# A change to a kernel

A Trainium2 kernel in raw Bass. Each change is traced through the code before it is run; then its result is given, and at the end why.

## The inputs

From the reference program:

~~~python
D_MODEL = 1024
BATCH = 1
SEQ = 512
DEPTH = 2
N_MIXERS = 4
RMS_EPS = 1e-6
LN_EPS = 1e-5
SSD_EXPAND = 2
SSD_D_INNER = SSD_EXPAND * D_MODEL
SSD_HEAD_DIM = 64
SSD_N_HEADS = SSD_D_INNER // SSD_HEAD_DIM
SSD_N_GROUPS = 8
SSD_HEADS_PER_GROUP = SSD_N_HEADS // SSD_N_GROUPS
SSD_D_STATE = 128
SSD_CONV = 4
SSD_CHUNK = 128
SSD_BC_DIM = SSD_N_GROUPS * SSD_D_STATE
SSD_CONV_DIM = SSD_D_INNER + 2 * SSD_BC_DIM
SSD_IN_DIM = SSD_D_INNER + SSD_CONV_DIM + SSD_N_HEADS
CONF_WIDTH = D_MODEL
CONF_KERNEL = 31
LRU_WIDTH = 1280
LRU_BLOCK = 256
LRU_N_BLOCKS = LRU_WIDTH // LRU_BLOCK
LRU_CONV = 4
LRU_C = 8.0
SGU_CHUNK = 128
SGU_FFN = 4 * D_MODEL
SGU_HALF = SGU_FFN // 2
SGU_GROUPS = 8
SGU_GROUP_DIM = SGU_HALF // SGU_GROUPS
FFN_HIDDEN = 2816
FFN_CONV = 3
_first_inputs = first_inputs
_narrow_inputs = first_inputs
DEPTH_2 = 1
MEM_LEN = 256
MLA_HEADS = 8
QK_NOPE = 64
QK_ROPE = 32
V_HEAD = 64
Q_LORA = 256
KV_LORA = 256
ROPE_THETA = 10000.0
Q_BLOCK = 128
S5_GROUP_CH = 16
def setup_inputs(seed=0):
    out = dict(first_inputs(seed))
    for name, value in second_inputs(seed + 1).items():
        if name != "x":
            out[name + "_2"] = value
    return out
def setup_inputs(seed=0):
    import zlib
    import numpy as np
    out = dict(_drawn_inputs(seed))
    spreads = {}
    factors = {}
    for name, (base, spread) in spreads.items():
        noise = np.random.default_rng([zlib.crc32(name.encode()), seed]).standard_normal(out[name].shape)
        drawn = base * np.exp(spread * noise) if base else spread * noise
        out[name] = __import__('jax').numpy.asarray(drawn.astype(out[name].dtype))
    for name, factor in factors.items():
        out[name] = (out[name] * factor).astype(out[name].dtype)
    return out
~~~

## The kernel

This version passes the check below. Parts that the changes do not touch are left out, as marked.

~~~python
from contextlib import ExitStack
import numpy as np
import concourse.bass as bass
from concourse import mybir
F32 = mybir.dt.float32
F32R = mybir.dt.float32r
BF16 = mybir.dt.bfloat16
I32 = mybir.dt.int32
ALU = mybir.AluOpType
ACT = mybir.ActivationFunctionType
AX = mybir.AxisListType
P = 128
T = 512
D = 1024
NK = D // P
TC = T // P
NSLOT = 2
NBANK = 4
SLOT = 8 * 512
# ... lines 20 to 30 left out
class Count:
# ... lines 32 to 38 left out
    def enter(self, i, per):
        self.s0, self.per, self.dyn = self.s, per, i * per
    def leave(self, n):
        assert self.s - self.s0 == self.per, (self.s - self.s0, self.per)
        self.s, self.dyn = self.s0 + n * self.per, 0
def at(ap, i):
    return ap[:, i, :] if isinstance(i, int) else ap[:, bass.ds(i, 1), :].squeeze(1)
def col(ap, i):
    return ap[:, i:i + 1] if isinstance(i, int) else ap[:, bass.ds(i, 1)]
# ... lines 48 to 51 left out
        self.rows, self.base, self.n = [], {}, 0
    def add(self, name, ap):
        n = ap.shape[0]
        self.base[name] = self.n
# ... lines 56 to 80 left out
def build(nc, A, out):
    ctx = ExitStack()
    with ctx:
        def sb(name, shape, dt=F32):
            return ctx.enter_context(nc.sbuf_tensor(name, shape, dt))
        def sb2(name, shape):
            with nc.sbuf_tensor(name + "_r", shape, F32R) as r:
                pass
            return sb(name, shape), r
        def sem(name):
            return ctx.enter_context(nc.semaphore(name))
# ... lines 92 to 110 left out
        ident = sb("ident", [P, P])
        ones = sb("ones", [P, P])
        tri = sb("tri", [P, P])
# ... lines 114 to 127 stand in the diff
            n = int(np.prod(shape))
            if dt == BF16:
                n = (n + 1) // 2
            a = top[0]
            top[0] += n
            assert top[0] <= ARENA, (top[0], ARENA)
            ap = arena[:, a:a + n]
            if dt != F32:
                ap = ap.bitcast(dt)
            if len(shape) == 2:
                ap = ap.rearrange("p (a b) -> p a b", b=shape[1])
            elif len(shape) == 3:
                ap = ap.rearrange("p (a b c) -> p a b c", b=shape[1], c=shape[2])
            return ap
        def carve_r(*shape):
            a = top[0]
            ap = carve(*shape)
            r = arena_r[:, a:top[0]]
            return ap, r if len(shape) == 1 else r.rearrange("p (a b) -> p a b", b=shape[1])
# ... lines 147 to 150 left out
        tp = [ctx.enter_context(nc.psum_tensor(f"tp{i}", [P, T], F32)) for i in range(NBANK)]
        mp = [ctx.enter_context(nc.psum_tensor(f"mp{i}", [P, T], F32)) for i in range(4)]
# ... lines 153 to 177 left out
        top[0] = 0
# ... lines 179 to 203 left out
        top[0] = ARENA - NSLOT * SLOT
        flat = lambda b: b[:].rearrange("p a b -> p (a b)")
# ... lines 206 to 209 left out
        top[0] = NBANK * T + 16 * T
        yhi = carve_r(16, T)
        top[0] = NBANK * T
        y_lo = carve_r(16, T)
        top[0] = NBANK * T
# ... lines 215 to 217 left out
        top[0] = NBANK * T
        ff_lo = carve_r(FFN_TILES, T)
        top[0] = NBANK * T
# ... lines 221 to 226 left out
        top[0] = NBANK * T
# ... lines 228 to 243 left out
        top[0] = second_top
# ... lines 245 to 260 left out
        top[0] = second_top
# ... lines 262 to 284 left out
        top[0] = ARENA - 4 * T
        us_hi, us_lo = carve_r(4, T), (us, us_r)
        top[0] = ARENA - NK * T
        gm_hi, gm_lo = carve_r(NK, T), (gm, gm_r)
        top[0] = NBANK * T
        memk = carve(2, D)
# ... lines 291 to 296 left out
        vx = carve(2, T)
        ox = carve(4, T)
# ... lines 299 to 326 stand in the diff
        rtmp = carve(TC * NE)
        m8 = carve(TC * 8, 8)
        gsc = carve(TC, 8)
        gmask = carve(TC, 8)
        gpair = carve(TC * 8, 8)
        geq = carve(TC * 8, 8)
# ... lines 333 to 340 stand in the diff
        ssil = [carve(T) for _ in range(2)]
        zrow = carve(D)
        top[0] = 0
        fin = [carve(D) for _ in range(4)]
        g3 = carve(D)
        b3 = carve(D)
# ... lines 347 to 349 left out
        top[0] = 0
        xtab = nc.dram_tensor("xtab", (NTOK + P, D), F32).ap()
        ytab = nc.dram_tensor("ytab", (NTOK + P, D), F32).ap()
        ALPHA = float(2.0 ** 0.25)
        MLA_SCALE = float(96 ** -0.5)
        X_SCALE = float(128 ** -0.5)
        att = [{k: sem(f"{n}_{k}") for k in ("scores", "masked", "exped", "normed", "turned", "evac", "pv", "out")}
# ... lines 357 to 361 left out
        sin_ready = sem("sin_ready")
        head_q = sem("head_q")
# ... lines 364 to 386 stand in the diff
        fin_in = sem("fin_in")
        fin_ready = sem("fin_ready")
        var_ready, rs_ready = sem("var_ready"), sem("rs_ready")
        wait_taken = sem("wait_taken")
        moe_row = sem("moe_row")
        moe_again = sem("moe_again")
        block = ctx.enter_context(nc.Block())
        GPER = {"pe": 13, "act": 15, "dve": 20}
        core = {e: sem(f"ssd_core_{e}") for e in GPER}
# ... lines 396 to 408 left out
        def _(sp):
# ... lines 410 to 481 left out
            def ffn(layer):
                up, down = A["f_up_w"][layer], A["f_down_w"][layer]
# ... lines 484 to 538 left out
            for two in range(2):
                half = slice(64 * two, 64 * two + 64)
                ld = A["s5_log_dt_2"][0].rearrange("(j two) -> two j", two=2)
                sp.dma_start(ldt[half, :], ld[two, :].partition_broadcast(64), allow_slow_non_contiguous=True).then_inc(in3, 16)
                for dst, name in ((bre, "s5_b_re_2"), (bim, "s5_b_im_2")):
                    v = A[name][0].rearrange("(j two) p h -> two p j h", two=2)
                    sp.dma_start(dst[half, :, :], v[two]).then_inc(in3, 16)
# ... lines 546 to 563 left out
            for e in done:
                sp.wait_ge(done[e], 36)
# ... lines 566 to 602 stand in the diff
                sp.wait_ge(done[e], 40)
            sp.dma_start(g3, A["ln3_g_2"][0].partition_broadcast(P)).then_inc(fin_in, 16)
# ... lines 605 to 613 left out
        def _(pool):
            ph = Count()
            chain = Count()
            def link(ins):
                chain.inc()
                ins.then_inc(pool_chain, 1)
                pool.wait_ge(pool_chain, chain.v)
            def select(m, op, base, step, ch):
                link(nc.gpsimd.memset(m[:], 0.0 if op == ALU.not_equal else 1.0))
                link(nc.gpsimd.affine_select(out=m[:], in_=m[:], compare_op=op, fill=1.0 if op == ALU.not_equal else 0.0,
                                             base=base, pattern=[[step, P]], channel_multiplier=ch))
# ... lines 625 to 635 left out
            nc.gpsimd.iota(iot, pattern=[[1, T]], base=0, channel_multiplier=0, allow_small_or_imprecise_dtypes=True)
            for _ in range(24, 37):
                phase_end(pool, "pool", ph)
            G = nc.gpsimd
# ... lines 640 to 647 stand in the diff
            for n in range(2 * TC):
                before = TOK_TILES + 2 * n if n < TC else RES_TILES + 2 * (n - TC)
# ... lines 650 to 653 left out
                G.dma_start(tab[c * P:(c + 1) * P, :], tokb[n % 2]).then_inc(tok_out, 16)
            pool.wait_ge(tok_out, 16 * (2 + 2 * TC))
            phase_end(pool, "pool", ph)
            phase_end(pool, "pool", ph)
# ... lines 658 to 663 stand in the diff
                pool.nop().then_inc(wait_taken, 1)
# ... lines 665 to 696 stand in the diff
            with pool.Else():
                pool.nop()
# ... lines 699 to 701 left out
        def _(pe):
# ... lines 703 to 850 left out
            pe.nop().then_inc(core["pe"], GPER["pe"])
# ... lines 852 to 937 left out
            def attention(s, n_items, per_head, blocks, q, k, v, o, probs, turned, before):
                for n in range(n_items + 3):
                    if n < n_items:
# ... lines 941 to 944 left out
                        nc.tensor.matmul(mp[n % 2][:, 0:nb * P], q(n), k(n, nb), start=True, stop=True).then_inc(s["scores"], 1)
                    m = n - 2
                    if 0 <= m < n_items:
# ... lines 948 to 952 left out
                        ins.then_inc(s["turned"], 1)
# ... lines 954 to 1040 left out
            ins.then_inc(rt["logits"], 1)
# ... lines 1042 to 1057 left out
            for c in range(TC):
                ins = nc.tensor.matmul(mp[2][:, 0:NE], ones[:], mask[:, c * NE:(c + 1) * NE], start=c == 0, stop=c == TC - 1)
            ins.then_inc(rt["pos"], 1)
            phase_end(pe, "pe", ph)
            def pos(x):
                return None if isinstance(x, int) and x <= 0 else x
            def wait(s, x):
                if pos(x) is not None:
                    pe.wait_ge(s, x)
            def m_idx(e, n, b):
# ... lines 1068 to 1127 stand in the diff
                with pe.Fori(0, 3) as bb:
                    with pe.Fori(0, NE) as e:
# ... lines 1130 to 1138 stand in the diff
            phase_end(pe, "pe", ph)
        @block.scalar
        def _(act):
# ... lines 1142 to 1145 left out
            chain = Count()
            def link(ins):
                chain.inc()
                ins.then_inc(act_chain, 1)
                act.wait_ge(act_chain, chain.v)
            def take(dst, func=ACT.Copy, bias=None, lo=0, hi=P, n=T, scale=1.0):
# ... lines 1152 to 1154 left out
                nc.scalar.activation(dst, b[lo:hi, 0:n], func, scale=scale, **kw).then_inc(tile_evac, 1)
# ... lines 1156 to 1162 left out
            def split_half(r, hi, a, b):
                nc.scalar.activation(hi[r][1][:, a:b], wring[r][:, a:b], ACT.Copy).then_inc(whi_ready, 1)
# ... lines 1165 to 1173 left out
            def split_x(x, hi, ks):
                for kk in ks:
                    nc.scalar.activation(hi[1][:, kk, :], x[0][:, kk, :], ACT.Copy).then_inc(xhi_ready, 1)
            def split_both(hi, k, n, x, xhi):
                r = slot_in()
                half = -(-k // 2)
# ... lines 1180 to 1203 left out
            def ssd_rows(g, js):
                for j in js:
                    nc.scalar.activation(acsm[j % 2][0:HEADS, :], acsT[0:HEADS, :], ACT.Copy,
                                         scale=col(ident[0:HEADS, :], 4 * g + j)).then_inc(core["act"], 1)
            def ssd_group(g, b, feed):
# ... lines 1209 to 1211 left out
                for ct in range(2):
# ... lines 1213 to 1215 left out
                    nc.scalar.activation(dst, src, ACT.Copy).then_inc(core["act"], 1)
                act.wait_ge(core["pe"], pe0 + 3)
                nc.scalar.activation(btk, mp[2][:].rearrange("p (c n) -> p c n", n=P), ACT.Copy).then_inc(core["act"], 1)
# ... lines 1219 to 1256 left out
            act.nop().then_inc(core["act"], GPER["act"])
            act.nop().then_inc(silu_ready, NBANK)
# ... lines 1259 to 1368 left out
            def head_take(h):
# ... lines 1370 to 1378 left out
                nc.scalar.activation(kh[b][64:96, :], kro[64:96, :], ACT.Copy).then_inc(sin_ready, 1)
            def attention(s, n_items, blocks, scale, probs, turned, nmx, rsm, after):
                for n in range(n_items + 2):
# ... lines 1382 to 1388 left out
                    if m >= 0:
                        act.wait_ge(s["turned"], m + 1)
# ... lines 1391 to 1404 left out
            act.nop().then_inc(s5_a, 1)
# ... lines 1406 to 1465 left out
            phase_end(act, "act", ph)
            layer_norm(NK, xc, uT, hT, ACT.Identity, lambda kk: pc("ln2_b", kk))
# ... lines 1468 to 1473 stand in the diff
                        if n >= 2 and half == 0:
                            act.wait_ge(tok_out, 16 * (n - 1 + 2))
                        take(tokb[n % 2][:, 512 * half:512 * half + 512])
# ... lines 1477 to 1485 left out
            phase_end(act, "act", ph)
            phase_end(act, "act", ph)
# ... lines 1488 to 1537 stand in the diff
            for c in range(TC):
                act.wait_ge(var_ready, c + 1)
# ... lines 1540 to 1542 left out
        def _(dve):
            ph = Count()
            chain = Count()
# ... lines 1546 to 1548 left out
            def link(ins):
                chain.inc()
                ins.then_inc(dve_chain, 1)
                dve.wait_ge(dve_chain, chain.v)
            slots = Count(8)
            nw, nx = Count(), Count()
            def split_half(r, hi, a, b):
                dve.wait_ge(whi_ready, nw.v + 1)
                V.tensor_tensor(wlo[r][:, a:b], wring[r][:, a:b], hi[r][1][:, a:b].bitcast(F32), ALU.subtract).then_inc(wlo_ready, 1)
# ... lines 1558 to 1563 left out
            def split_x(x, hi, ks):
                for kk in ks:
                    dve.wait_ge(xhi_ready, nx.v + 1)
                    V.tensor_tensor(x[1][:, kk, :], x[0][:, kk, :], hi[1][:, kk, :].bitcast(F32), ALU.subtract).then_inc(xlo_ready, 1)
                    nx.inc()
            def split_both(hi, k, n, x, xhi):
                r = slots.s % NSLOT
                slots.inc()
                half = -(-k // 2)
# ... lines 1573 to 1583 left out
            def layer_norm(k, src, centred, gain, n=T):
# ... lines 1585 to 1587 left out
                for kk in range(k):
                    V.tensor_tensor(centred[:, kk, :], src[:, kk, :], rinv[:, 0:n], ALU.subtract).then_inc(xc_ready, 1)
# ... lines 1590 to 1619 left out
            def ssd_group(g, b, feed):
# ... lines 1621 to 1623 left out
                V.tensor_tensor(cbm, m3, tri[:].unsqueeze(1).broadcast_to([P, TC, P]), ALU.mult).then_inc(core["dve"], 1)
# ... lines 1625 to 1664 left out
            dve.nop().then_inc(conv_ready, NBANK)
# ... lines 1666 to 1691 left out
            V.tensor_tensor(dend, mp[2][:, 0:P], acs, ALU.subtract).then_inc(dend_ready, 1)
# ... lines 1693 to 1695 left out
            dve.nop().then_inc(core["dve"], GPER["dve"])
# ... lines 1697 to 1724 left out
            def ffn(layer):
# ... lines 1726 to 1728 left out
                def pair(p, b):
# ... lines 1730 to 1739 left out
                    V.tensor_tensor(at(ffa, p), sgate[b % 2][:], acc[(2 * b + 1) % NBANK][:], ALU.mult).then_inc(glu_ready, 1)
# ... lines 1741 to 1758 left out
            dve.nop().then_inc(glu_ready, 2)
# ... lines 1760 to 1765 left out
            for j0 in range(0, NK, 2):
# ... lines 1767 to 1773 left out
                for t in range(CONF_TAPS):
                    for j in pair:
# ... lines 1776 to 1779 left out
                        else:
                            dve.wait_ge(dve_chain, chain.v - 1)
# ... lines 1782 to 1837 left out
            def attention(s, n_items, per_head, blocks, causal, scale, probs, mx, nmx, rsm, rrc, out_tile, after):
                for n in range(n_items + 1):
                    if n < n_items:
                        nb = blocks(n)
                        dve.wait_ge(s["scores"], n + 1)
                        if n >= 3:
                            dve.wait_ge(s["turned"], n - 2)
# ... lines 1845 to 1907 left out
            for dst, a, b, op in ((bda, bre, bim, ALU.subtract), (bdb, bim, bre, ALU.add)):
                link(V.tensor_tensor(btmp, b, wide(11), ALU.mult))
                link(V.tensor_tensor(y5.rearrange("p (a b) -> p a b", b=32)[:, :, 0:16], a, wide(10), ALU.mult))
                for two in range(2):
                    half = slice(64 * two, 64 * two + 64)
# ... lines 1913 to 1921 left out
            def phases(j):
# ... lines 1923 to 1929 left out
                for n, (dst, shift) in enumerate(dsts):
                    ins = V.tensor_tensor(dst, wtb[n], dst, ALU.subtract).then_inc(s5_ph, 1)
# ... lines 1932 to 1971 left out
            for m in range(NK):
# ... lines 1973 to 1980 left out
                dve.nop().then_inc(conv_ready, 1)
# ... lines 1982 to 2008 left out
            dve.wait_ge(rt["scores"], 1)
# ... lines 2010 to 2030 left out
            link(V.tensor_tensor(e8(sel), e8(sel), gm_flat.unsqueeze(2).broadcast_to([P, TC * 8, 8]), ALU.mult))
            link(V.tensor_tensor(e8(sel), e8(sel), gflat.unsqueeze(2).broadcast_to([P, TC * 8, 8]), ALU.add))
# ... lines 2033 to 2035 left out
            for c in range(TC):
                ins = V.match_replace(rtmp[:, c * NE:(c + 1) * NE], m8[:, c, :], sel[:, c * NE:(c + 1) * NE], -3e38)
            link(ins)
            link(V.tensor_tensor(mask, rtmp, sel, ALU.not_equal))
            link(V.tensor_tensor(rtmp, scr, mask, ALU.mult))
# ... lines 2041 to 2047 stand in the diff
                tiles.inc()
# ... lines 2049 to 2053 left out
                dve.nop().then_inc(conv_ready, 1)
                dve.nop().then_inc(glu_ready, 1)
            for m in range(NK):
                dve.wait_ge(tile_evac, tiles.v + 1)
                r = raw[tiles.s % NBANK][:, PAD:PAD + T]
                V.scalar_tensor_tensor(sq[:, m, :], hT[:, m, :], ALPHA, r, ALU.mult, ALU.add).then_inc(conv_ready, 1)
                tiles.inc()
                nconv.inc()
# ... lines 2062 to 2067 stand in the diff
            link(V.tensor_scalar(pflat, pflat, -1.0, None, ALU.add))
            link(V.tensor_reduce(cntf, mp[2][:, 0:NE], AX.X, ALU.max))
            link(V.tensor_copy(cnti, cntf))
            phase_end(dve, "dve", ph)
# ... lines 2072 to 2138 stand in the diff
            for c in range(TC):
                dve.wait_ge(fin_in, 16 * (3 + c))
                for half in range(2):
                    ins = V.bn_stats(bst[:, 2 * c + half, :], fin[c][:, 512 * half:512 * half + 512])
# ... lines 2143 to 2146 left out
                link(V.tensor_scalar(fin[c], fin[c], mv[:, c, 0:1], rs3[:, c:c + 1], ALU.subtract, ALU.mult))
# ... lines 2148 to 2165 left out
~~~

## The check

Each version is built for the chip and then run in the instruction-level simulator with its race detector on. The run must end, and the outputs must be finite and agree with the reference within bounds. A version can fail by a data race, a semaphore race, a deadlock, NaN or inf, wrong values, a read of memory that it has not written, or a refusal by the build. The simulator fills memory that was never written with NaN and refuses most reads of bytes that still belong to an earlier tile. The race detector takes semaphore waits and drains, with what follows from them, as order. Queue order serves between TensorE's matmuls and transposes, except in the row-tile case below; on another engine it does not order a compute instruction's write after an earlier compute instruction's read, whatever the distance. It also counts as data races, when nothing orders them, two engines on one PSUM bank and 32-partition quadrant, reads included; two matmuls from different row tiles of one tiling mode into one bank and quadrant; and two Pool instructions in which different Q7 cores both read or both write the same 16 partitions, the cores being counted from each operand's start partition. A wait on an engine's compute instruction covers its earlier compute instructions. Most reads of SBUF or PSUM bytes last written under another tensor's name are refused, padding included.

## Change 1, to the kernel above

~~~diff
--- before.py
+++ after.py
@@ -114,14 +114,14 @@
         stri = sb("stri", [P, P])
         kc = sb("kc", [P, 4])
         pcol = sb("pcol", [P, NPB * P])
-        hT = sb("hT", [P, NK, T])
+        hT, hT_r = sb2("hT", [P, NK, T])
         uT, uT_r = sb2("uT", [P, NK, T])
         sq, sq_r = sb2("sq", [P, NK, T])
         wring, wlo = zip(*[sb2(f"wring{r}", [P, SLOT]) for r in range(NSLOT)])
         raw = [sb(f"raw{r}", [P, PAD + T]) for r in range(NBANK)]
         std = sb("std", [P, T])
         rinv = sb("rinv", [P, T])
-        ARENA = 27900
+        ARENA = 28080
         arena, arena_r = sb2("arena", [P, ARENA])
         top = [0]
         def carve(*shape, dt=F32, at_=None):
@@ -299,28 +299,37 @@
         xpb = [carve(256) for _ in range(3)]
         xpt = [carve(256) for _ in range(2)]
         xsm = [carve(16) for _ in range(4)]
-        NE, CAP, NTOK = 64, P, T
+        NE, CAP, NTOK, RING = 64, P, T, 8
         CONVS = 32 + 16 + 8 + 2 * (2 * FFN_TILES + 8) + 8 + 8 + 8 + 8 + 8 + (2 + 8)
         TOK_TILES = (NPB_TILES + NK + 32 + 16 + 8 + 2 * (2 * FFN_TILES + 8) + 16 + 8 + 26 + 32 + 8 + 5 + 32 + 16 + 8
                      + NK + 10 + 8)
         RES_TILES = TOK_TILES + 8 + (4 + 8)
         top[0] = 0
         wgu = (wring[0], wring[1], flat(uT), flat(sq))
-        wdn = [carve(2, D) for _ in range(4)]
+        wgu_lo = (wlo[0], wlo[1], flat(uT_r), flat(sq_r))
+        wdn, wdn_lo = zip(*[carve_r(2 * D) for _ in range(4)])
         xe = [carve(D) for _ in range(2)]
-        xeT = [carve(NK, P) for _ in range(2)]
+        xe_hi, xe_lo = [[carve_r(NK, P)[1] for _ in range(2)] for _ in range(2)]
         ye = [carve(D) for _ in range(2)]
-        oneh = [carve(4, P) for _ in range(2)]
+        oneh = [carve_r(4, P)[1] for _ in range(2)]
         silg = carve(256)
         actE = carve(256)
-        actET = carve(2, P)
-        sidx = [carve(1, dt=I32) for _ in range(4)]
-        swt = [carve(1) for _ in range(4)]
+        act_hi, act_lo = carve_r(2, P)[1], carve_r(2, P)[1]
+        sidx = [carve(1, dt=I32) for _ in range(RING)]
+        swt = [carve(1) for _ in range(RING)]
         sidf = carve(2)
         slotrow = carve(P)
         slotcol = carve(2)
         posm = carve(TC, NE)
-        rinfo = carve(TC * NE, 3)
+        rinfo = carve_r(TC * NE, 4)[1]
+        pose = carve(TC)
+        cntf = carve(1)
+        cnti = carve(1, dt=I32)
+        moe_top = top[0]
+        wgu_hi = (flat(hT_r), carve_r(SLOT)[1])
+        wdn_hi = [carve_r(2 * D)[1] for _ in range(2)]
+        top[0] = moe_top
+        slotid = carve(TC * NE, 2)
         scr = carve(TC * NE)
         sel = carve(TC * NE)
         mask = carve(TC * NE)
@@ -333,8 +342,6 @@
         rden = carve(TC)
         rbias = carve(NE)
         wrt = carve(NK, NE)
-        cntf = carve(1)
-        cnti = carve(1, dt=I32)
         sc_c2 = carve(4 + 64)
         tokb = [carve(D) for _ in range(2)]
         sact = carve(2, T)
@@ -364,23 +371,25 @@
         s5_a, s5_b, s5_c = sem("s5_tables"), sem("s5_rotated"), sem("s5_products")
         s5_ph, s5_yd = sem("s5_phases"), sem("s5_y_done")
         s5_cat = sem("s5_params")
-        rt = {k: sem(f"router_{k}") for k in ("logits", "scores", "mask", "pos")}
+        rt = {k: sem(f"router_{k}") for k in ("logits", "scores", "weights", "weights_hi", "pos")}
         tok_out = sem("tok_out")
         wg_ready = [sem(f"wg_ready{b}") for b in range(4)]
         wd_ready = [sem(f"wd_ready{b}") for b in range(4)]
         moe = {k: sem(f"moe_{k}") for k in (
-            "onehot",
+            "pose", "onehot",
             "idx",
             "conv",
             "turned",
-            "xT",
+            "xhi", "xlo",
+            "ghi", "glo",
+            "dhi", "dlo",
             "gu",
             "silu",
             "act",
             "actturned",
-            "actT",
+            "acthi", "actlo",
             "down",
-            "y0", "y1",
+            "y",
             "scattered",
         )}
         gathered = [sem(f"gathered{b}") for b in range(2)]
@@ -566,37 +575,46 @@
             sp.dma_start(wrt, A["w_router_2"][0].rearrange("(k p) n -> p k n", p=P)).then_inc(in3, 16)
             sp.dma_start(rbias, A["router_bias_2"][0].partition_broadcast(P)).then_inc(in3, 16)
             sp.dma_start(sc_c2, A["shape_constants"]).then_inc(in3, 16)
-            def expert_weights(e, b, used=None):
-                gu = A["w_exp_gu_2"][0].rearrange("e (k p) n -> p e k n", p=P)
-                dn = A["w_exp_down_2"][0].rearrange("e (k p) n -> p e k n", p=P)
-                pick = lambda ap: ap[:, e, :, :] if isinstance(e, int) else ap[:, bass.ds(e, 1), :, :].squeeze(1)
-                gu, dn = pick(gu), pick(dn)
+            pick = lambda ap, e: ap[:, e, :, :] if isinstance(e, int) else ap[:, bass.ds(e, 1), :, :].squeeze(1)
+            def expert_gu(e, b, used=None):
+                gu = pick(A["w_exp_gu_2"][0].rearrange("e (k p) n -> p e k n", p=P), e)
                 dst = wgu[b][:, :].rearrange("p (k n) -> p k n", n=512)
                 if used is not None:
                     sp.wait_ge(moe["gu"], used)
                 for a, z in ((0, 3), (3, 6), (6, 8)):
                     sp.dma_start(dst[:, a:z, :], gu[:, a:z, :]).then_inc(wg_ready[b], 16)
+            def expert_down(e, b, used=None):
+                dn = pick(A["w_exp_down_2"][0].rearrange("e (k p) n -> p e k n", p=P), e)
                 if used is not None:
                     sp.wait_ge(moe["down"], used)
-                sp.dma_start(wdn[b], dn).then_inc(wd_ready[b], 16)
+                sp.dma_start(wdn[b].rearrange("p (k n) -> p k n", n=D), dn).then_inc(wd_ready[b], 16)
             tiles.inc(8)
             sp.wait_ge(tile_done, tiles.v)
-            expert_weights(0, 0)
-            expert_weights(1, 1)
+            for e in range(2):
+                expert_gu(e, e)
+                expert_down(e, e)
             for e in done:
                 sp.wait_ge(done[e], 37)
-            expert_weights(2, 2)
-            expert_weights(3, 3)
-            with sp.Fori(0, NE // 4 - 1) as i:
+            for e in range(2, 4):
+                expert_gu(e, e)
+                expert_down(e, e)
+            expert_gu(4, 0, 1)
+            with sp.Fori(0, NE // 4 - 2) as i:
                 for k in range(4):
-                    expert_weights(4 * i + 4 + k, k, 4 * i + 1 + k)
+                    expert_gu(4 * i + 5 + k, (k + 1) % 4, 4 * i + 2 + k)
+                    expert_down(4 * i + 4 + k, k, 4 * i + 1 + k)
+            for e in range(NE - 4, NE):
+                if e + 1 < NE:
+                    expert_gu(e + 1, (e + 1) % 4, e - 2)
+                expert_down(e, e % 4, e - 3)
             for e in done:
                 sp.wait_ge(done[e], 39)
             crowded = sp.value_load(cnti[0:1, 0:1])
             with sp.If(crowded > CAP):
                 with sp.Fori(0, 3) as bb:
                     with sp.Fori(0, NE) as e:
-                        expert_weights(e, 0, NE * bb + e + NE)
+                        expert_gu(e, 0, NE * bb + e + NE)
+                        expert_down(e, 0, NE * bb + e + NE)
             with sp.Else():
                 sp.nop()
             for e in done:
@@ -640,8 +658,8 @@
             G.iota(slotrow, pattern=[[1, P]], base=0, channel_multiplier=0, allow_small_or_imprecise_dtypes=True)
             link(G.iota(slotcol[:, 0:1], pattern=[[0, 1]], base=NTOK, channel_multiplier=1, allow_small_or_imprecise_dtypes=True))
             G.tensor_scalar(slotcol[:, 1:2], slotcol[:, 0:1], -1.0, None, ALU.mult)
-            G.iota(rinfo[:, :, 0:1], pattern=[[P, TC], [0, NE]], base=0, channel_multiplier=1, allow_small_or_imprecise_dtypes=True)
-            G.memset(rinfo[:, :, 1:2], 1.0)
+            G.iota(slotid[:, :, 0:1], pattern=[[P, TC], [0, NE]], base=0, channel_multiplier=1, allow_small_or_imprecise_dtypes=True)
+            G.memset(slotid[:, :, 1:2], 1.0)
             link(G.memset(zrow, 0.0))
             G.dma_start(xtab[NTOK:NTOK + P, :], zrow).then_inc(tok_out, 16)
             G.dma_start(ytab[NTOK:NTOK + P, :], zrow).then_inc(tok_out, 16)
@@ -658,6 +676,15 @@
             def wait(s, x):
                 if not (isinstance(x, int) and x <= 0):
                     pool.wait_ge(s, x)
+            def m_onehot(e, n, b):
+                wait(moe["idx"], n - 1)
+                mine = posm[:, :, e:e + 1] if isinstance(e, int) else posm[:, :, bass.ds(e, 1)]
+                G.tensor_copy(pose.unsqueeze(2), mine).then_inc(moe["pose"], 1)
+                pool.wait_ge(moe["pose"], n + 1)
+                pool.nop().then_inc(wait_taken, 1)
+                for c in range(TC):
+                    ins = G.tensor_scalar(oneh[b][:, c, :], slotrow, pose[:, c:c + 1], None, ALU.is_equal)
+                ins.then_inc(moe["onehot"], 1)
             def m_gather(n, b, q):
                 wait(moe["conv"], n + 1)
                 wait(moe["turned"], n - 1)
@@ -665,32 +692,45 @@
                 G.indirect_dma_start(out=xe[b], out_offset=None, in_=xtab,
                                      in_offset=bass.IndirectOffsetOnAxis(ap=sidx[q], axis=0)).then_inc(gathered[b], 16)
             def m_scatter(n, b, q):
-                wait(moe["y0"], n + 1)
-                wait(moe["y1"], n + 1)
+                wait(moe["y"], n * 2 + 2)
                 wait(moe["scattered"], 16 * n)
                 pool.nop().then_inc(wait_taken, 1)
                 G.indirect_dma_start(out=ytab, out_offset=bass.IndirectOffsetOnAxis(ap=sidx[q], axis=0), in_=ye[b],
                                      in_offset=None, compute_op=ALU.add).then_inc(moe["scattered"], 16)
             def m_step(e, k):
-                if not isinstance(e, int) or e + 2 < NE:
-                    m_gather(e + 2, k % 2, (k + 2) % 4)
-                m_scatter(e, k % 2, k)
-            m_gather(0, 0, 0)
-            m_gather(1, 1, 1)
-            for e in range(4):
+                fixed = isinstance(e, int)
+                if not fixed or e + 4 < NE:
+                    m_onehot(e + 4, e + 4, k % 2)
+                if not fixed or e + 3 < NE:
+                    m_gather(e + 3, (k + 1) % 2, (k + 3) % RING)
+                if not fixed or e >= 1:
+                    m_scatter(e - 1, (k + 1) % 2, (k - 1) % RING)
+            for e in range(2):
+                m_onehot(e, e, e)
+            for e in range(2, 4):
+                m_onehot(e, e, e % 2)
+                m_gather(e - 2, e % 2, e - 2)
+            m_gather(2, 0, 2)
+            for e in range(RING):
                 m_step(e, e)
-            with pool.Fori(0, NE // 4 - 2) as i:
-                for k in range(4):
-                    m_step(4 * i + 4 + k, k)
-            for e in range(NE - 4, NE):
-                m_step(e, e % 4)
+            with pool.Fori(0, NE // RING - 2) as i:
+                for k in range(RING):
+                    m_step(RING * i + RING + k, k)
+            for e in range(NE - RING, NE):
+                m_step(e, e % RING)
+            m_scatter(NE - 1, 1, RING - 1)
             pool.wait_ge(moe["scattered"], 16 * NE)
             phase_end(pool, "pool", ph)
             crowded = pool.value_load(cnti[0:1, 0:1])
             with pool.If(crowded > CAP):
                 with pool.Fori(0, 3) as bb:
+                    G.tensor_scalar(slotrow, slotrow, float(CAP), None, ALU.add).then_inc(moe_row, 1)
+                    pool.wait_ge(moe_row, bb + 1)
+                    pool.nop().then_inc(wait_taken, 1)
                     with pool.Fori(0, NE) as e:
                         n = NE * bb + e + NE
+                        wait(moe["idx"], n)
+                        m_onehot(e, n, 0)
                         m_gather(n, 0, 0)
                         m_scatter(n, 0, 0)
                 pool.wait_ge(moe["scattered"], 16 * 4 * NE)
@@ -1068,60 +1108,65 @@
                 wait(moe["onehot"], n + 1)
                 wait(moe["conv"], n)
                 for c in range(TC):
-                    ins = nc.tensor.matmul(mp[1][:, 0:3], oneh[b][:, c, :], at(rinfo, c * NE + e), start=c == 0, stop=c == TC - 1)
+                    ins = nc.tensor.matmul(mp[1][:, 0:4], oneh[b][:, c, :], at(rinfo, c * NE + e), start=c == 0, stop=c == TC - 1)
                 ins.then_inc(moe["idx"], 1)
             def m_turn(n, b, g_value):
                 pe.wait_ge(gathered[b], g_value)
-                wait(moe["xT"], n)
+                wait(moe["xlo"], n)
                 for k in range(NK):
                     ins = nc.tensor.transpose(tp[2 + k // 4][:, (k % 4) * P:(k % 4 + 1) * P], xe[b][:, k * P:(k + 1) * P], ident[:])
                 ins.then_inc(moe["turned"], 1)
-            def m_gu(n, b, q, w_value):
-                pe.wait_ge(wg_ready[q], w_value)
-                wait(moe["xT"], n + 1)
+            def m_gu(n, b, q):
+                wait(moe["xlo"], n + 1)
                 wait(moe["act"], n - 1)
-                w = wgu[q][:, :].rearrange("p (k n) -> p k n", n=512)
+                hi, lo = [w[:, :].rearrange("p (k n) -> p k n", n=512) for w in (wgu_hi[b], wgu_lo[q])]
                 for k in range(NK):
-                    ins = nc.tensor.matmul(tp[b][:], xeT[b][:, k, :], w[:, k, :], start=k == 0, stop=k == NK - 1)
+                    if k % 2 == 0:
+                        wait(moe["glo"], n * 4 + (k // 2 + 1))
+                    nc.tensor.matmul(tp[b][:], xe_hi[b][:, k, :], hi[:, k, :], start=k == 0, stop=False)
+                    nc.tensor.matmul(tp[b][:], xe_hi[b][:, k, :], lo[:, k, :], start=False, stop=False)
+                    ins = nc.tensor.matmul(tp[b][:], xe_lo[b][:, k, :], hi[:, k, :], start=False, stop=k == NK - 1)
                 ins.then_inc(moe["gu"], 1)
             def m_actturn(n):
                 wait(moe["act"], n + 1)
-                wait(moe["actT"], n)
+                wait(moe["actlo"], n)
                 for k in range(2):
                     ins = nc.tensor.transpose(mp[0][:, k * P:(k + 1) * P], actE[:, k * P:(k + 1) * P], ident[:])
                 ins.then_inc(moe["actturned"], 1)
-            def m_down(n, q, w_value):
-                wait(moe["actT"], n + 1)
-                pe.wait_ge(wd_ready[q], w_value)
-                wait(moe["y0"], n)
-                wait(moe["y1"], n)
-                for half in range(2):
-                    for k in range(2):
-                        ins = nc.tensor.matmul(mp[2 + half][:], actET[:, k, :], wdn[q][:, k, 512 * half:512 * half + 512],
-                                               start=k == 0, stop=k == 1)
+            def m_down(n, b, q):
+                wait(moe["actlo"], n + 1)
+                wait(moe["y"], n * 2)
+                hi, lo = [w[:, :].rearrange("p (k n) -> p k n", n=D) for w in (wdn_hi[b], wdn_lo[q])]
+                for k in range(2):
+                    wait(moe["dlo"], n * 2 + (k + 1))
+                    for half in range(2):
+                        s = slice(512 * half, 512 * half + 512)
+                        nc.tensor.matmul(mp[2 + half][:], act_hi[:, k, :], hi[:, k, s], start=k == 0, stop=False)
+                        nc.tensor.matmul(mp[2 + half][:], act_hi[:, k, :], lo[:, k, s], start=False, stop=False)
+                        ins = nc.tensor.matmul(mp[2 + half][:], act_lo[:, k, :], hi[:, k, s], start=False, stop=k == 1)
                 ins.then_inc(moe["down"], 1)
             def m_step(e, k):
-                b = k % 2
-                half = (e - b) // 2 if isinstance(e, int) else None
-                turn_no = half if half is not None else (loop_i * 2 + 2 + k // 2)
-                loads = (e - k) // 4 + 1 if isinstance(e, int) else loop_i + 2
-                m_gu(e, b, k, 48 * loads)
-                if not isinstance(e, int) or e + 1 < NE:
-                    m_turn(e + 1, 1 - b, 16 * (turn_no + 1 + b))
+                fixed = isinstance(e, int)
+                turn_no = (e + 1) // 2 if fixed else loop_i * (RING // 2) + (RING // 2 + (k + 1) // 2)
+                if not fixed or e + 1 < NE:
+                    m_turn(e + 1, (k + 1) % 2, turn_no * 16 + 16)
+                if not fixed or e + 3 < NE:
+                    m_idx(e + 3, e + 3, (k + 1) % 2)
+                m_gu(e, k % 2, k % 4)
+                if not fixed or e >= 1:
+                    m_down(e - 1, (k + 1) % 2, (k - 1) % 4)
                 m_actturn(e)
-                if not isinstance(e, int) or e + 2 < NE:
-                    m_idx(e + 2, e + 2, b)
-                m_down(e, k, 16 * loads)
-            m_idx(0, 0, 0)
-            m_idx(1, 1, 1)
+            for e in range(3):
+                m_idx(e, e, e % 2)
             m_turn(0, 0, 16)
-            for e in range(4):
+            for e in range(RING):
                 m_step(e, e)
-            with pe.Fori(0, NE // 4 - 2) as loop_i:
-                for k in range(4):
-                    m_step(4 * loop_i + 4 + k, k)
-            for e in range(NE - 4, NE):
-                m_step(e, e % 4)
+            with pe.Fori(0, NE // RING - 2) as loop_i:
+                for k in range(RING):
+                    m_step(RING * loop_i + RING + k, k)
+            for e in range(NE - RING, NE):
+                m_step(e, e % RING)
+            m_down(NE - 1, 1, 3)
             phase_end(pe, "pe", ph)
             crowded = pe.value_load(cnti[0:1, 0:1])
             with pe.If(crowded > CAP):
@@ -1130,9 +1175,9 @@
                         n = NE * bb + e + NE
                         m_idx(e, n, 0)
                         m_turn(n, 0, NE * 16 * bb + 16 * e + 16 * (NE // 2 + 1))
-                        m_gu(n, 0, 0, NE * 48 * bb + 48 * e + 48 * (NE // 4 + 1))
+                        m_gu(n, 0, 0)
                         m_actturn(n)
-                        m_down(n, 0, NE * 16 * bb + 16 * e + 16 * (NE // 4 + 1))
+                        m_down(n, 0, 0)
             with pe.Else():
                 pe.nop()
             phase_end(pe, "pe", ph)
@@ -1468,6 +1513,8 @@
             phase_end(act, "act", ph)
             act.wait_ge(rt["logits"], 1)
             nc.scalar.activation(scr, mp[0][:, 0:TC * NE], ACT.Sigmoid).then_inc(rt["scores"], 1)
+            act.wait_ge(rt["weights"], 1)
+            nc.scalar.activation(rinfo[:, :, 2:3], rtmp.unsqueeze(2), ACT.Copy).then_inc(rt["weights_hi"], 1)
             def take_rows(ns):
                 for n in ns:
                     for half in range(2):
@@ -1488,50 +1535,70 @@
             def wait(s, x):
                 if not (isinstance(x, int) and x <= 0):
                     act.wait_ge(s, x)
+            def m_xhi(n, b):
+                wait(moe["turned"], n + 1)
+                wait(moe["gu"], n - 1)
+                for half in range(2):
+                    nc.scalar.activation(xe_hi[b][:, 4 * half:4 * half + 4, :],
+                                         tp[2 + half][:].rearrange("p (k n) -> p k n", n=P), ACT.Copy).then_inc(moe["xhi"], 1)
+            def m_ghi(n, b, q, w_value):
+                wait(wg_ready[q], w_value)
+                wait(moe["gu"], n - 1)
+                for c in range(4):
+                    s = slice(1024 * c, 1024 * c + 1024)
+                    nc.scalar.activation(wgu_hi[b][:, s], wgu[q][:, s], ACT.Copy).then_inc(moe["ghi"], 1)
+            def m_dhi(n, b, q, w_value):
+                wait(wd_ready[q], w_value)
+                wait(moe["down"], n - 1)
+                for c in range(2):
+                    s = slice(1024 * c, 1024 * c + 1024)
+                    nc.scalar.activation(wdn_hi[b][:, s], wdn[q][:, s], ACT.Copy).then_inc(moe["dhi"], 1)
             def m_silu(n, b):
                 wait(moe["gu"], n + 1)
                 wait(moe["act"], n)
                 nc.scalar.activation(silg, tp[b][:, 0:256], ACT.Silu).then_inc(moe["silu"], 1)
-            def m_xT(n, b):
-                wait(moe["turned"], n + 1)
-                wait(moe["gu"], n - 1)
-                for half in range(2):
-                    ins = nc.scalar.activation(xeT[b][:, 4 * half:4 * half + 4, :],
-                                               tp[2 + half][:].rearrange("p (k n) -> p k n", n=P), ACT.Copy)
-                ins.then_inc(moe["xT"], 1)
-            def m_actT(n):
+            def m_acthi(n):
                 wait(moe["actturned"], n + 1)
                 wait(moe["down"], n)
-                nc.scalar.activation(actET, mp[0][:, 0:256].rearrange("p (k n) -> p k n", n=P), ACT.Copy).then_inc(moe["actT"], 1)
-            def m_y0(n, b):
+                nc.scalar.activation(act_hi, mp[0][:, 0:256].rearrange("p (k n) -> p k n", n=P), ACT.Copy).then_inc(moe["acthi"], 1)
+            def m_y(n, b):
                 wait(moe["down"], n + 1)
                 wait(moe["scattered"], 16 * n - 16)
-                nc.scalar.activation(ye[b][:, 0:512], mp[2][:], ACT.Copy).then_inc(moe["y0"], 1)
+                for half in range(2):
+                    nc.scalar.activation(ye[b][:, 512 * half:512 * half + 512], mp[2 + half][:], ACT.Copy).then_inc(moe["y"], 1)
             def m_step(e, k):
-                b = k % 2
-                m_silu(e, b)
-                if not isinstance(e, int) or e + 1 < NE:
-                    m_xT(e + 1, 1 - b)
-                m_actT(e)
-                m_y0(e, b)
-            m_xT(0, 0)
-            for e in range(4):
+                fixed = isinstance(e, int)
+                loads = lambda j: (e + j) // 4 + 1 if fixed else i * (RING // 4) + (RING // 4 + (k + j) // 4 + 1)
+                if not fixed or e + 1 < NE:
+                    m_xhi(e + 1, (k + 1) % 2)
+                    m_ghi(e + 1, (k + 1) % 2, (k + 1) % 4, loads(1) * 48)
+                m_silu(e, k % 2)
+                m_dhi(e, k % 2, k % 4, loads(0) * 16)
+                if not fixed or e >= 1:
+                    m_y(e - 1, (k + 1) % 2)
+                m_acthi(e)
+            m_ghi(0, 0, 0, 48)
+            m_xhi(0, 0)
+            for e in range(RING):
                 m_step(e, e)
-            with act.Fori(0, NE // 4 - 2) as i:
-                for k in range(4):
-                    m_step(4 * i + 4 + k, k)
-            for e in range(NE - 4, NE):
-                m_step(e, e % 4)
+            with act.Fori(0, NE // RING - 2) as i:
+                for k in range(RING):
+                    m_step(RING * i + RING + k, k)
+            for e in range(NE - RING, NE):
+                m_step(e, e % RING)
+            m_y(NE - 1, 1)
             phase_end(act, "act", ph)
             crowded = act.value_load(cnti[0:1, 0:1])
             with act.If(crowded > CAP):
                 with act.Fori(0, 3) as bb:
                     with act.Fori(0, NE) as e:
                         n = NE * bb + e + NE
-                        m_xT(n, 0)
+                        m_ghi(n, 0, 0, NE * 48 * bb + 48 * e + 48 * (NE // 4 + 1))
+                        m_dhi(n, 0, 0, NE * 16 * bb + 16 * e + 16 * (NE // 4 + 1))
+                        m_xhi(n, 0)
                         m_silu(n, 0)
-                        m_actT(n)
-                        m_y0(n, 0)
+                        m_acthi(n)
+                        m_y(n, 0)
             with act.Else():
                 act.nop()
             phase_end(act, "act", ph)
@@ -2041,7 +2108,9 @@
             link(V.tensor_reduce(rden, c4(rtmp), AX.X, ALU.add))
             link(V.reciprocal(rden, rden))
             link(V.tensor_tensor(c4(rtmp), c4(rtmp), rden.unsqueeze(2).broadcast_to([P, TC, NE]), ALU.mult))
-            link(V.tensor_scalar(rinfo[:, :, 2:3], rtmp.unsqueeze(2), 2.5, None, ALU.mult))
+            V.tensor_scalar(rtmp, rtmp, 2.5, None, ALU.mult).then_inc(rt["weights"], 1)
+            dve.wait_ge(rt["weights_hi"], 1)
+            V.tensor_tensor(rinfo[:, :, 3:4], rtmp.unsqueeze(2), rinfo[:, :, 2:3].bitcast(F32), ALU.subtract)
             tiles.inc(8)
             for j in range(2):
                 dve.wait_ge(tile_evac, tiles.v + 2)
@@ -2062,6 +2131,7 @@
             assert nconv.s == CONVS
             tiles.inc(8)
             phase_end(dve, "dve", ph)
+            V.tensor_copy(rinfo[:, :, 0:2], slotid)
             dve.wait_ge(rt["pos"], 1)
             pflat = posm.rearrange("p c e -> p (c e)")
             link(V.scalar_tensor_tensor(pflat, mp[1][:, 0:TC * NE], 1.0, mask, ALU.add, ALU.mult))
@@ -2072,67 +2142,81 @@
             def wait(s, x):
                 if not (isinstance(x, int) and x <= 0):
                     dve.wait_ge(s, x)
-            def m_onehot(e, n, b):
-                wait(moe["idx"], n - 1)
-                for c in range(TC):
-                    ins = V.tensor_scalar(oneh[b][:, c, :], slotrow, col(pflat, c * NE + e), None, ALU.is_equal)
-                ins.then_inc(moe["onehot"], 1)
             def m_conv(n, q, again=None):
                 wait(moe["idx"], n + 1)
-                wait(moe["scattered"], 16 * n - 48)
+                wait(moe["scattered"], 16 * n - 16 * (RING - 1))
                 ins = V.tensor_scalar(sidf[:, 0:1], mp[1][:, 1:2], slotcol[:, 1:2], slotcol[:, 0:1], ALU.mult, ALU.add)
+                V.tensor_copy(sidf[:, 1:2], mp[1][:, 3:4])
                 if again is None:
+                    ins = V.tensor_copy(swt[q], mp[1][:, 2:3])
                     link(ins)
                 else:
-                    ins.then_inc(moe_again, 1)
+                    V.tensor_copy(swt[q], mp[1][:, 2:3]).then_inc(moe_again, 1)
                     dve.wait_ge(moe_again, again)
-                V.tensor_copy(swt[q], mp[1][:, 2:3])
+                V.tensor_tensor(swt[q], swt[q], sidf[:, 1:2], ALU.add)
                 V.tensor_tensor(sidx[q], sidf[:, 0:1], mp[1][:, 0:1], ALU.add).then_inc(moe["conv"], 1)
                 wait(moe["conv"], n + 1)
+            def m_xlo(n, b):
+                for half in range(2):
+                    wait(moe["xhi"], n * 2 + (half + 1))
+                    k = slice(4 * half, 4 * half + 4)
+                    ins = V.tensor_tensor(xe_lo[b][:, k, :], tp[2 + half][:].rearrange("p (k n) -> p k n", n=P),
+                                          xe_hi[b][:, k, :].bitcast(F32), ALU.subtract)
+                ins.then_inc(moe["xlo"], 1)
+            def m_glo(n, b, q):
+                for c in range(4):
+                    wait(moe["ghi"], n * 4 + (c + 1))
+                    s = slice(1024 * c, 1024 * c + 1024)
+                    V.tensor_tensor(wgu_lo[q][:, s], wgu[q][:, s], wgu_hi[b][:, s].bitcast(F32), ALU.subtract).then_inc(moe["glo"], 1)
+            def m_dlo(n, b, q):
+                for c in range(2):
+                    wait(moe["dhi"], n * 2 + (c + 1))
+                    s = slice(1024 * c, 1024 * c + 1024)
+                    V.tensor_tensor(wdn_lo[q][:, s], wdn[q][:, s], wdn_hi[b][:, s].bitcast(F32), ALU.subtract).then_inc(moe["dlo"], 1)
             def m_act(n, b, q):
                 wait(moe["silu"], n + 1)
                 wait(moe["actturned"], n)
                 V.scalar_tensor_tensor(actE, tp[b][:, 256:512], swt[q], silg, ALU.mult, ALU.mult).then_inc(moe["act"], 1)
-            def m_y1(n, b):
-                wait(moe["down"], n + 1)
-                wait(moe["scattered"], 16 * n - 16)
-                V.tensor_copy(ye[b][:, 512:1024], mp[3][:]).then_inc(moe["y1"], 1)
+            def m_actlo(n):
+                wait(moe["acthi"], n + 1)
+                V.tensor_tensor(act_lo, mp[0][:, 0:256].rearrange("p (k n) -> p k n", n=P), act_hi.bitcast(F32),
+                                ALU.subtract).then_inc(moe["actlo"], 1)
             def m_step(e, k):
                 fixed = isinstance(e, int)
+                if not fixed or e + 3 < NE:
+                    m_conv(e + 3, (k + 3) % RING)
+                if not fixed or e + 1 < NE:
+                    m_xlo(e + 1, (k + 1) % 2)
+                    m_glo(e + 1, (k + 1) % 2, (k + 1) % 4)
                 m_act(e, k % 2, k)
-                if not fixed or e + 2 < NE:
-                    m_conv(e + 2, (k + 2) % 4)
-                if not fixed or e + 3 < NE:
-                    m_onehot(e + 3, e + 3, (k + 3) % 2)
-                m_y1(e, k % 2)
-            m_onehot(0, 0, 0)
-            m_onehot(1, 1, 1)
-            m_conv(0, 0)
-            m_conv(1, 1)
-            m_onehot(2, 2, 0)
-            for e in range(4):
+                m_dlo(e, k % 2, k % 4)
+                m_actlo(e)
+            for e in range(3):
+                m_conv(e, e)
+            m_glo(0, 0, 0)
+            m_xlo(0, 0)
+            for e in range(RING):
                 m_step(e, e)
-            with dve.Fori(0, NE // 4 - 2) as i:
-                chain.enter(i, 4)
-                for k in range(4):
-                    m_step(4 * i + 4 + k, k)
-            chain.leave(NE // 4 - 2)
-            for e in range(NE - 4, NE):
-                m_step(e, e % 4)
+            with dve.Fori(0, NE // RING - 2) as i:
+                chain.enter(i, RING)
+                for k in range(RING):
+                    m_step(RING * i + RING + k, k)
+            chain.leave(NE // RING - 2)
+            for e in range(NE - RING, NE):
+                m_step(e, e % RING)
             phase_end(dve, "dve", ph)
             crowded = dve.value_load(cnti[0:1, 0:1])
             with dve.If(crowded > CAP):
                 with dve.Fori(0, 3) as bb:
-                    V.tensor_scalar(slotrow, slotrow, float(CAP), None, ALU.add).then_inc(moe_row, 1)
-                    dve.wait_ge(moe_row, bb + 1)
-                    dve.nop().then_inc(wait_taken, 1)
                     with dve.Fori(0, NE) as e:
                         n = NE * bb + e + NE
-                        m_onehot(e, n, 0)
                         dve.wait_ge(moe["scattered"], NE * 16 * bb + 16 * e + 16 * NE)
                         m_conv(n, 0, again=NE * bb + e + 1)
+                        m_glo(n, 0, 0)
+                        m_dlo(n, 0, 0)
+                        m_xlo(n, 0)
                         m_act(n, 0, 0)
-                        m_y1(n, 0)
+                        m_actlo(n)
             with dve.Else():
                 dve.nop()
             phase_end(dve, "dve", ph)
~~~

### Trace

1. Hunks in order.
 - SBUF: `hT` gains alias `hT_r`; ARENA goes from 27900 to 28080.
 - Carves: RING=8; `wgu_lo`, `wdn_lo`, `xe_hi/lo`, `act_hi/lo`, four-column `rinfo`, `pose`, `wgu_hi`, `wdn_hi`, `slotid`; `cntf`, `cnti` move.
 - Semaphores: `weights`, `weights_hi`, `pose`, `xhi/xlo`, `ghi/glo`, `dhi/dlo`, `acthi/actlo`, `y`.
 - SP: loads split into `expert_gu` and `expert_down`.
 - Pool: iota into `slotid`; `m_onehot` moves here, using `pose`; gathers run three ahead; `slotrow` update moves here.
 - PE: three-term matmuls, four-column index matmul, `m_down` one step late.
 - ACT: `rinfo` column 2, `m_xhi`, `m_ghi`, `m_dhi`, `m_y`.
 - DVE: `rinfo` columns 0, 1 and 3; `m_conv` adds the low weight; `m_xlo`, `m_glo`, `m_dlo`, `m_actlo`.

2. Does the arena fit? In words: `wdn` 8192, `xe` 10240, `xe_hi/lo` 14336, `ye` 16384, `oneh` 17408, `silg`+`actE` 17920, `act_hi/lo` 18432, `sidx`+`swt` 18448, `sidf` 18450, `slotrow` 18578, `slotcol` 18580, `posm` 18836, `rinfo` 19860, `pose` 19864, counters 19866. Then `wgu_hi[1]` ends at 23962 and `wdn_hi` at 28058. The other branch: `slotid` 20378, three of 256 to 21146, `rtmp` and `m8` 21658, `gsc`/`gmask` 21722, `gpair`/`geq` 22234, `rden` 22238, `rbias` 22302, `wrt` 22814, `sc_c2` 22882, `tokb` 24930, `sact` 25954, `ssil` 26978, `zrow` 28002. Both stay under 28080 words (112320 bytes). The total with other SBUF tensors cannot be formed; growth is 720 bytes.

3. Does `wgu_hi`/`wdn_hi` overwrite live bytes? They cover `slotid`, `mask`, `tokb` and `zrow`. `slotid` is read by `V.tensor_copy(rinfo[:, :, 0:2], slotid)` before that engine's `phase_end`; the table DMAs are closed by `pool.wait_ge(tok_out, 16 * (2 + 2 * TC))` before Pool's. `cnti` and `posm` lie below `moe_top`. The body of `phase_end` is left out.

4. Names. `rinfo` is written and read only as `arena_r`, all four columns. `wgu` is written by DMA as `wring`/`uT`/`sq`, read by ACT under that name, then rewritten in place as `wgu_lo` and read by PE as that. `wgu_hi[0]` is only `hT_r`. Consistent.

5. `rinfo` weights: DVE increments `weights` on `rtmp`, ACT waits 1, DVE waits `weights_hi` 1. `rtmp` read and column 2 read are both ordered.

6. `m_conv`. Three instructions, then `link(ins)` on the third covers the earlier two; `swt` is added, `sidx` increments `conv`, and `wait(moe["conv"], n + 1)` closes the reuse of `sidf`. Each DVE operation has at most one PSUM tensor input. `chain.enter(i, RING)`: one link per step, eight per trip, six trips. `sidx[q]` for n=8 waits scattered 16, thus scatter 0. For n=63 it waits 896, thus scatter 55, the same slot.

7. PSUM banks. `tp[2]`: ACT `m_xhi`, then DVE after `xhi` 2n+1; PE's next turn waits `xlo`. `mp[0]`: ACT, then DVE after `acthi`, PE waits `actlo`. `tp[b]`: ACT silu, then DVE after `silu`, and `m_gu(n)` waits `act` n-1, i.e. expert n-2. `mp[2]`, `mp[3]`: PE waits `y` 2n. No pair is open.

8. Can it stall? Step 0: PE turns 1 (needs `xlo` 1, gather 1), idx(3) (onehot 3, conv 3), gu(0) (`glo` 4), actturn(0). ACT does xhi(1), ghi(1), silu(0), dhi(0), acthi(0). DVE does conv(3), xlo(1), glo(1), act(0), dlo(0), actlo(0). Pool onehot(4) waits idx 3, already given by the prologue. A middle step, e=20: onehot(24) waits idx 23, given in step 19; gather(23) waits conv 24, fed by idx(23) in step 20, and turned 22, fed by turn(21). scatter(19) waits `y` 40 from down(19) in step 20. The last step, e=63: down(62), then down(63) after the loop, `y` 128. No cycle.

9. Weight loads. Fixed: `loads(1)*48` at e=7 is 144, the third load of slot 0, expert 8. In the loop, i=0, k=0: i*2 + 2 + 0 + 1 = 3 for slot 1, expert 9: third load. Correct. SP reload of expert 4 waits gu 1.

10. Pool `m_onehot` has a new single buffer, `pose`, with no double copy. The lines: `wait(moe["idx"], n - 1)`; `G.tensor_copy(pose.unsqueeze(2), mine).then_inc(moe["pose"], 1)`; `pool.wait_ge(moe["pose"], n + 1)`; then four `G.tensor_scalar(oneh[b][:, c, :], slotrow, pose[:, c:c + 1], ...)`, the last incrementing `onehot`. The read after the write is closed by the wait on `pose`. Is the next write of `pose` held behind these four reads?

11. Prologue: `for e in range(2): m_onehot(e, e, e)`. n=0: no idx wait (-1), copy, wait pose 1, four reads, `onehot` 1. n=1: idx value 0 is skipped by the helper, so the `tensor_copy` into `pose` follows at once. The only Pool wait so far is `pose` ≥ 1, which precedes the reads. Nothing waits on `onehot` on Pool. So the write of n=1 is ordered after the reads of n=0 by queue order alone, which the check does not accept on Pool for a write after a read. The Trainium skill's GPSIMD engine reference also says that completion does not hold back the next Pool instruction.

12. Does a later wait cover it in steady state? At e=20, Pool does onehot(24), gather(23), scatter(19), then onehot(25) with idx ≥ 24. idx 24 is the matmul of expert 23, implying onehot(23) only. gather(23) waits conv 24, again onehot(23); scatter(19) waits `y` 40, produced after PE's idx(23). None depends on onehot(24), whose reads of `pose` stay open. The idx distance of two suits the double `oneh`, not the single `pose`.

13. Remaining: `oneh[b]` reuse is closed by idx n-1. The `slotrow` update for blocks after the first comes after a scatter wait that implies the one-hot; the branch waits `idx` n. These are sound.

14. Weighing: the unordered rewrite of `pose` occurs on every schedule, first at expert 1 and again every step. Space, stall and values gave nothing earlier. The forecast is that the race detector reports a write of `pose` against the preceding `tensor_scalar` reads on Pool.

Verdict before the run: it fails with a data race (chance of passing: 8 in 100).

### Result

The version failed with a data race.

~~~text
RaceCondition: Single-core race (core 0)
WRITE(arena) without proper synchronization with prior op READ(arena) which is Pool instruction #39, but this WRITE is only synchronized with Pool instructions through #38.
Prior Instruction I-989 :  PL TensorScalarPtr out=[dt.float32r@arena_r_set+16384:[[28080, 128], [1, 128]]] in=[dt.float32@arena_set+18450:[[28080, 128], [1, 128]], dt.float32@arena_set+19860:[[28080, 128], [1, 1]]] op0=AluOpType.is_equal reverse0=False op1=AluOpType.bypass reverse1=False apply_transpose=False is_tensor_scalar_addr=False is_scalar_tensor_tensor=False is_tensor_tensor_scan=False negate_second_output=False 
Current Instruction I-993 :  PL TensorCopy out=[dt.float32@arena_set+19860:[[28080, 128], [1, 4]]] in=[dt.float32@arena_set+18581:[[28080, 128], [64, 4]]]  update:S[moe_pose]++1
~~~

## Trying a fix

Steps 10 to 12 found this. I-993 is `m_onehot`'s `TensorCopy` for expert 1 (source 18581), writing `pose` at 19860; I-989, Pool #39, is a `tensor_scalar` still reading it there. Pool is known only through #38. The rewrite needs `onehot` ≥ n.

~~~diff
--- before.py
+++ after.py
@@ -680,4 +680,5 @@
                 wait(moe["idx"], n - 1)
                 mine = posm[:, :, e:e + 1] if isinstance(e, int) else posm[:, :, bass.ds(e, 1)]
+                wait(moe["onehot"], n)
                 G.tensor_copy(pose.unsqueeze(2), mine).then_inc(moe["pose"], 1)
                 pool.wait_ge(moe["pose"], n + 1)
~~~

The last of expert n-1's four reads raises `onehot` to n, and a wait on it covers the other three, so every rewrite of `pose` is ordered, in the prologue, the loop and the crowded branch alike. The count comes from earlier Pool instructions, so no cycle or new space arises. The risk is a fault hidden behind this early stop, in the rebuilt pipeline, its semaphore counts or the split arithmetic; the printed orders there look closed. Chance of passing: 76 in 100.

The patched version passed the check.

The run confirms that the wait on `onehot` closes the race and hid no second fault that the check sees; the patched version was not run on a chip. It cures the fault: the copy now follows the completion of the last four reads. It gives up the overlap of that copy with those reads, and two `pose` buffers would be another mend. Whether the run entered the crowded branch is not shown.

## Why change 1 failed

The deciding rule is the check's: queue order on Pool does not order a write after an earlier read, and a wait on the copy's own semaphore covers the copy, not the reads after it. Before the change `m_onehot` ran on DVE and read `col(pflat, c * NE + e)` straight from the position table, so no scratch buffer was rewritten; the lag of two on `idx` had only the double `oneh` to protect.

On a chip harm is not expected (not run): copy and reads start at the same partition, and the Trainium skill's GPSIMD engine reference says a core starts the next instruction once it finishes its share of the last. Its warning concerns partitions that a different core wrote.

The trace in hindsight. The forecast was right. Step 11 decided it, and step 12 rightly carried it to the steady state.

Step 8 is false in "idx(3) (onehot 3, conv 3)" if these are counts: `m_idx(3, 3, ...)` waits `onehot` 4, from `n + 1`, and `conv` 3. Its no-stall conclusion stands, since Pool issues one-hot 3 in its prologue. Step 14's "again every step" is too wide: `m_step` issues a one-hot only while `e + 4 < NE`, so the last four steps rewrite no `pose`.

The message bears out step 2's 16384, 18580 and 19860. The pass of the patched version settles, for the paths that the check ran, the doubts on space, stalls, PSUM order and weight counts in steps 2 to 9. Step 3 rested partly on the left-out body of `phase_end`.

To carry over. When work on Pool, or on another engine but TensorE, goes through a new single scratch buffer, look before the next write for an explicit drain of that engine, or for a wait on the last reader's semaphore, on a later compute instruction of the reader's engine, or on work that itself waited for that reader; a wait on the writer's own semaphore, or one with a lag of two made for a double buffer, does not cover those reads for the checker.
